# A change to a kernel

A Trainium2 kernel in raw Bass. Each change is traced through the code before it is run; then its result is given, and at the end why.

## The inputs

From the reference program:

~~~python
D_MODEL = 1024
BATCH = 1
SEQ = 512
DEPTH = 1
PLE_DIM = 256
MIX_WIDTH = D_MODEL
ATTN_WIDTH = MIX_WIDTH // 2
CONV_WIDTH = MIX_WIDTH - ATTN_WIDTH
V_DIM = 64
NOPE_DIM = 64
ROPE_DIM = 32
N_ATTN_HEADS = ATTN_WIDTH // V_DIM
Q_RANK = D_MODEL // 4
KV_RANK = D_MODEL // 4
N_CONV_GROUPS = 8
CONV_K = 3
IN_COLS = Q_RANK + KV_RANK + ROPE_DIM + 3 * CONV_WIDTH
D_FF = ((8 * D_MODEL // 3 + 255) // 256) * 256
ROPE_THETA = 10000.0
Q_BLOCK = 128
EPS = 1e-6
DEPTH_2 = 2
CHUNK = 64
N_MIXERS = 2
RET_HEADS = 4
RET_DK = D_MODEL // RET_HEADS
RET_DV = 2 * RET_DK
RET_QK = RET_HEADS * RET_DK
RET_VW = RET_HEADS * RET_DV
ROPE_BASE = 10000.0
ATT_HEADS = 16
ATT_DH = D_MODEL // ATT_HEADS
PAST_CHUNKS = 8
BAND_PAST = PAST_CHUNKS * CHUNK
BAND = (PAST_CHUNKS + 1) * CHUNK
MAX_REL = 256
REL_TABLE = MAX_REL + CHUNK
D_FF_2 = 4 * D_MODEL
_drawn_inputs = setup_inputs
def setup_inputs(seed=0):
    out = dict(first_inputs(seed))
    for name, value in second_inputs(seed + 1).items():
        if name != "x":
            out[name + "_2"] = value
    return out
def setup_inputs(seed=0):
    import zlib
    import numpy as np
    out = dict(_drawn_inputs(seed))
    spreads = {}
    factors = {'ple_norm': 3.065,
     'mix_norm_g_2': 4.024,
     'ret_gn_g_2': 8.0,
     'att_rel_bias_2': 8.0,
     'mlp_norm_g_2': 3.259}
    for name, (base, spread) in spreads.items():
        noise = np.random.default_rng([zlib.crc32(name.encode()), seed]).standard_normal(out[name].shape)
        drawn = base * np.exp(spread * noise) if base else spread * noise
        out[name] = __import__('jax').numpy.asarray(drawn.astype(out[name].dtype))
    for name, factor in factors.items():
        out[name] = (out[name] * factor).astype(out[name].dtype)
    return out
~~~

## The kernel

This version passes the check below. Parts that the changes do not touch are left out, as marked.

~~~python
from contextlib import ExitStack
import concourse.bass as bass
from concourse import mybir
F32 = mybir.dt.float32
F32R = mybir.dt.float32r
I32 = mybir.dt.int32
ALU = mybir.AluOpType
ACT = mybir.ActivationFunctionType
P = 128
S = 512
D = 1024
KD = D // P
CH = 2048
EPS = 1e-6
MASKED = -3.0e38
# ... lines 16 to 37 left out
MLP_GROUPS = 4
# ... lines 39 to 48 left out
    def __init__(self, prev, groups, iters=1):
        self.chunks, self.groups, self.iters = len(groups), sum(groups), iters
        self.upto = [sum(groups[:j]) for j in range(len(groups) + 1)]
        self.prev = prev
        self.chunk0, self.raw0, self.group0, self.pair0 = prev.end() if prev else (0, 0, 0, (0, 0))
        self.odd = self.group0 % 2
        self.pair = tuple((self.groups + (p == self.odd)) // 2 for p in (0, 1))
        assert iters == 1 or self.chunks % 2 == 0
        assert self.raw0 % 2 == self.chunk0 % 2
# ... lines 58 to 65 left out
    def chunk(self, j, i=0):
        return Chunk(self, j, i)
    def group(self, pos, i=0):
        return Group(self, pos, i)
class Chunk:
    def __init__(self, ph, j, i):
        self.slot = (ph.chunk0 + j) % 2
        self.number = ph.chunk0 + j + i * ph.chunks
        self.loads = ((ph.raw0 + j) // 2 + 1) * 16 + i * (ph.chunks // 2 * 16)
        self.early = isinstance(self.number, int) and self.number < 2
        first = isinstance(i, int) and i == 0 and j < 2 and ph.prev is not None
        self.raw_free = ph.prev.raw_free(j) if first else self.number - 1
        if j >= 2:
            self.two_before = ph.group0 + i * ph.groups + ph.upto[j - 1]
        elif j == 1 and not self.early:
            self.two_before = ph.group0 + i * ph.groups
        elif not self.early:
            self.two_before = ph.group0 - ph.prev.last_groups()
class Group:
    def __init__(self, ph, pos, i):
        self.pair = (pos + ph.odd) % 2
        self.done = ph.group0 + pos + 1 + i * ph.groups
        self.empty = (ph.pair0[self.pair] + pos // 2) * 2 + i * (2 * ph.pair[self.pair])
        self.virgin = isinstance(self.empty, int) and self.empty == 0
# ... lines 90 to 93 left out
class Mlp:
    BLOCKS, LOADS, UPS, TAKEN, PARTS = 11, 7, 4, 9, 12
    A11, A12, S3, M, A21, S1, S4 = range(4, 11)
    AT_ONCE = (S1, S4)
    Q1, Q7, Q6, Q2, Q4, Q5, Q3 = 1, 2, 3, 4, 5, 6, 8
    def __init__(self, prev, layer):
        self.prev, self.layer, self.first = prev, layer, MLP_GROUPS * layer
        self.chunk0, self.raw0, self.group0, self.pair0 = prev.end()
# ... lines 102 to 108 left out
    def ready(self, g, b, half):
        return self.chunk0 + 2 * (self.BLOCKS * g + b) + half + 1
    def done(self, g, b, half):
        return self.group0 + 2 * (self.BLOCKS * g + b) + half + 1
    def released(self, g, b, half):
# ... lines 114 to 118 left out
        before = divmod(n - 2, self.BLOCKS)
# ... lines 120 to 132 left out
    def taken(self, g, product):
        return (self.first + g) * self.TAKEN + product
    def part(self, g, n):
        return (self.first + g) * self.PARTS + n
    def sums(self, g, n):
        return (self.first + g) * 8 + n
# ... lines 139 to 153 left out
FFN_LAST = Phase(FFN, [1] * 10)
GATE = Phase(FFN_LAST, [1] * 4)
RET = Phase(GATE, [1, 1, 1, 1, 1, 1, 2, 2], RH)
MLP_A = Mlp(RET, 0)
ATT_ORDER = [(kind, g) for kind, g in zip("qkvqkvqkvqkvoooo", (0, 0, 0, 1, 1, 1, 2, 2, 2, 3, 3, 3, 0, 1, 2, 3))]
ATT = Phase(MLP_A, [4 if kind == "o" else 1 for kind, _ in ATT_ORDER])
# ... lines 160 to 166 left out
def pair_at(quarter):
    return divmod(quarter - ATT_FIRST, ATT_EVERY) if quarter >= ATT_FIRST else (-1, -1)
# ... lines 169 to 178 stand in the diff
N_MIX = Norm(None, 8, 8)
N_Q = Norm(N_MIX, 2, 2)
N_KV = Norm(N_Q, 2, 2)
N_CONVG = Norm(N_KV, 4, 4)
N_ATTG = Norm(N_CONVG, 4, 4)
N_POST = Norm(N_ATTG, 8, 0)
N_FFN = Norm(N_POST, 8, 8)
N_PLE = Norm(N_FFN, 8, 0, halves=True)
# ... lines 187 to 196 stand in the diff
 conv_ur conv_tap conv conv_out0 conv_out1 conv_read conv_inv att_weighed w_part kv_hi q_rope qr_hi qr_lo q_nope_hi r_squared ext_built mask_set
 pair_s pair_mx pair_nmx pair_exp pair_rs pair_p pair_t pair_hi pair_lo pair_pv pair_shift pair_o
 post_x o_zero ffn_hi ffn_lo ple_x ple_xhi ple_xlo ple_n ple_e
# ... lines 200 to 208 stand in the diff
        def sb(name, shape, dt=F32):
            return ctx.enter_context(nc.sbuf_tensor(name, shape, dt))
        s = {name: ctx.enter_context(nc.semaphore(name)) for name in SEMAPHORES}
        raw_ready = [s["raw_ready0"], s["raw_ready1"]]
# ... lines 213 to 217 left out
        hn_hi = sb("hn_hi", [P, KD, S], F32R)
        hn_lo = sb("hn_lo", [P, KD, S], F32R)
# ... lines 220 to 225 left out
        raw = sb("raw", [P, 2, CH])
# ... lines 227 to 230 left out
        tab = sb("tab", [P, 2, S])
        aux_at = nc.sbuf_base
        aux = sb("aux", [P, 4, S])
        ident = sb("ident", [P, P])
        ones_r = sb("ones_r", [P, P], F32R)
        ones = ones_r[:, :].bitcast(F32)
# ... lines 237 to 244 left out
        small = sb("small", [P, 5, 8])
        gain_pair = sb("gain_pair", [P, 2])
        rstd = sb("rstd", [P, S])
        ps = ctx.enter_context(nc.psum_tensor("ps", [P, 8, S], F32))
        ssq, sq, tmp, r_bc = scr[:, 0, :], scr[:, 1:3, :], scr[:, 3:5, :], scr[:, 5, :]
        sflat = scr[:, :, :].rearrange("p a b -> p (a b)")
        mx, nmx, sm, rs, r_col = (small[:, n, :] for n in range(5))
# ... lines 252 to 287 left out
        FFN_SPLIT = 2
# ... lines 289 to 291 left out
        GATE_SPLIT = 4
        GATE_ORDER = tuple(range(GATE_SPLIT, KD)) + tuple(range(GATE_SPLIT))
        gate_e_hi, gate_e_lo = hid_lo[:, 8:12, :], hid_lo[:, 12:16, :]
# ... lines 295 to 315 left out
        class Pair:
            scale = 1.0
            def __init__(self, p):
                self.p = self.nth = p
# ... lines 320 to 357 left out
        class TwoPair(Pair):
            negated = (7, 8)
            def __init__(self, p):
                self.p, self.group, self.half = p, p // 2, p % 2
                self.nth = ONE_PAIRS + p
                self.slot = 8 * (self.group % 2)
                self.other = ATT.group(ATT.upto[1 + (ATT_FIRST + ATT_EVERY * p) // 4])
                self.merged = p < ATT_PAIRS - 1
# ... lines 366 to 394 left out
        x_tok = o_buf[:, :, :].rearrange("p (t h) s -> p t (h s)", t=4)
        u_squared = x
# ... lines 397 to 413 left out
        def part_of(what, n):
# ... lines 415 to 418 left out
            if what == "b":
                return u_squared[:, 2 * n:2 * n + 2, 0:256], [ap[:, B21, rows, :] for ap in hid_blocks]
            return sum_of(what, n), [ap[:, T_AT[what], rows, :] for ap in hid_blocks]
        def sum_of(what, n):
# ... lines 423 to 428 stand in the diff
        def ret_score(j):
# ... lines 430 to 434 left out
        def _(sp):
# ... lines 436 to 473 left out
            sp.wait_ge(s["conv_out0"], 2)
            sp.wait_ge(s["conv_out1"], 2)
            sp.dma_start(aux[:, 2:4, :].rearrange("p a (b c) -> p (a b) c", b=2),
                         T["p"][0, 0].rearrange("(t p) c -> p t c", p=P)).then_inc(s["rows_in"], 16)
            for m in range(2, 4):
                load(WOUT.chunk(m), w_out[m], KD)
# ... lines 480 to 486 stand in the diff
                for j in range(pairs):
                    load(ph.chunk(2 * j, i), w_gate[g * 4 + j], KD)
                    load(ph.chunk(2 * j + 1, i), w_up[g * 4 + j], KD)
            down = T["w_down"][0, 0:2048, :].rearrange("(g k p) (m c) -> g m p k c", p=P, k=8, c=256)
# ... lines 491 to 515 left out
            def load_mlp(ml, aux_free, last):
# ... lines 517 to 522 left out
                for g in range(MLP_GROUPS):
# ... lines 524 to 529 left out
                    for half in range(2):
                        sp.dma_start(a21[:, half, :].rearrange("p (k c) -> p k c", k=2),
                                     w2[g, 0, 1, :, 2 * half:2 * half + 2, :]).then_inc(s["a21_in"], 16)
                    if g == 0:
                        sp.wait_ge(*aux_free)
                    else:
                        sp.wait_ge(s["w_lo_ready"], ml.ready(g - 1, ml.S4, 1))
# ... lines 537 to 543 stand in the diff
                    load_raw(g, 5, w2[g, 1, 0], 4)
                    load_raw(g, 6, w2[g, 1, 1], 4)
                    if g + 1 < MLP_GROUPS:
# ... lines 547 to 576 left out
        def _(pool):
# ... lines 578 to 632 left out
            before = (FFN_LAST.chunk0 + 6 - first) // 2
# ... lines 634 to 674 left out
        def _(pe):
# ... lines 676 to 691 left out
            def product(c, g, kt, cols, m0, act_hi, act_lo, act_wait=None, ks=None, start=True, stop=True):
                hi = w_hi[:, c.slot, 0:kt * cols].rearrange("p (k c) -> p k c", k=kt)
                lo = w_lo[:, c.slot, 0:kt * cols].rearrange("p (k c) -> p k c", k=kt)
                ks = ks or range(kt)
                if start:
                    group_empty(g)
                for k in ks:
                    if act_wait is not None:
                        act_wait(k)
                    for m in range(2):
                        at = slice((m0 + m) * P, (m0 + m) * P + P)
                        ins = three(ps[:, g.bank(m), :], hi[:, k, at], lo[:, k, at],
                                    act_hi[:, k, :], act_lo[:, k, :], start and k == ks[0], stop and k == ks[-1])
                if stop:
                    ins.then_inc(s["group_done"], 1)
                return ins
# ... lines 708 to 714 left out
            def stat_halves(norm, half, halves=sq_halves):
                pe.wait_ge(s["norm_acc"], norm.acc0 + norm.n + half)
                if half == 0:
                    pe.wait_ge(s["norm_ln"], norm.index)
                ins = pe.matmul(ps[:, 7, :], ones_r[:, :], halves[:, half, :],
                                start=half == 0, stop=half == 1, skip_group_check=True)
                if half:
                    ins.then_inc(s["norm_stat"], 1)
            def stat_columns(norm):
                pe.wait_ge(s["norm_acc"], norm.acc0 + norm.n - 1)
                for t in range(4):
                    ins = pe.matmul(ps[:, 6, t:t + 1], ssq[:, t * P:(t + 1) * P], ones[:, 0:1], start=True, stop=True)
                ins.then_inc(s["col_stat"], 1)
# ... lines 728 to 812 left out
            def pair_scores(a, tiles):
                p = a.p
                for t in tiles:
# ... lines 816 to 818 left out
                        pe.wait_ge(a.sem("mx"), 8 * a.nth + 2)
# ... lines 820 to 825 left out
                    last = len(parts[0]) - 1
# ... lines 827 to 837 left out
                pe.wait_ge(a.sem("mx"), 8 * a.nth + 2)
# ... lines 839 to 936 left out
            def ffn_new(k):
                pe.wait_ge(s["norm_lo"], N_FFN.out0 + FFN_ORDER.index(k) + 1)
# ... lines 939 to 941 left out
                    stat(N_FFN)
# ... lines 943 to 949 stand in the diff
                    for m in range(2):
                        at = slice(m * P, m * P + P)
                        ins = three(ps[:, 4 + m, :], hi[:, k, at], lo[:, k, at], ffn_e_hi[:, k, :], ffn_e_lo[:, k, :],
                                    k == 0, k == FFN_SPLIT - 1)
                ins.then_inc(s["apart_done"], 1)
# ... lines 955 to 982 left out
            def gate_product(m, ks, wait, start=True, stop=True):
                return product(GATE.chunk(m), GATE.group(m), KD, 256, 0, hn_hi, hn_lo, wait, ks, start, stop)
            def gate_new(k):
# ... lines 986 to 994 stand in the diff
                pe.wait_ge(s["gate_e_lo"], k + 1)
                for m in range(2):
                    at = slice(m * P, m * P + P)
                    ins = three(ps[:, 4 + m, :], hi[:, k, at], lo[:, k, at], gate_e_hi[:, k, :], gate_e_lo[:, k, :],
                                k == 0, k == GATE_SPLIT - 1)
            ins.then_inc(s["apart_done"], 1)
# ... lines 1001 to 1095 left out
                    pe.wait_ge(s["mlp_up_taken"], ml.ups(g, m - 2))
# ... lines 1097 to 1148 left out
            def mlp(ml, norm, kept, between=None):
                def in_second(k):
                    if k >= 4:
                        to_tokens(kept, k - 4)
                    if 3 <= k < 5:
                        stat_halves(norm, k - 3)
                def in_third(k):
                    if k < 4:
                        to_tokens(kept, 4 + k)
                for g in range(MLP_GROUPS):
                    for m in range(4):
                        mlp_up(ml, g, m, normed(norm) if (g, m) == (0, 0) else None,
                               {(0, 1): in_second, (0, 2): in_third}.get((g, m)))
                    if g:
                        pe.wait_ge(s["mlp_taken"], ml.taken(g - 1, ml.Q2))
                    else:
                        pe.wait_ge(s["x_copied"], kept + KD)
                    for b, act_block, bank, opens in PRODUCTS:
                        if b == ml.A12:
                            pe.wait_ge(s["mlp_up_taken"], ml.ups(g, 3))
                        if b == ml.M:
                            pe.wait_ge(s["mlp_taken"], ml.taken(g, ml.Q1))
                        if b == ml.A21:
                            pe.wait_ge(s["mlp_taken"], ml.taken(g, ml.Q7))
                        if b == ml.S1:
                            pe.wait_ge(s["mlp_taken"], ml.taken(g, ml.Q6))
                        mlp_product(ml, g, b, act_block, bank, opens,
                                    between if g == MLP_GROUPS - 1 and b == ml.S4 else None)
            def to_features(f):
                if f == 4:
                    pe.wait_ge(s["mlp_taken"], MLP_A.taken(MLP_GROUPS - 1, Mlp.Q5 + 1))
# ... lines 1180 to 1186 stand in the diff
            def late_features():
                for f in range(4, KD):
# ... lines 1189 to 1223 left out
            def att_new(k):
                if k in (6, 0):
                    for f in ((0, 1) if k == 6 else (2, 3)):
# ... lines 1227 to 1238 stand in the diff
                    a = PAIRS[p]
                    if phase == 0:
                        if a.half == 0:
                            pe.wait_ge(s["att_in_lo"], a.group * 4 + 4)
# ... lines 1243 to 1245 left out
                            pe.wait_ge(a.sem("mx"), 8 * a.nth + 2)
# ... lines 1247 to 1254 left out
                        pair_values(a, 0)
                        pair_transposes(a, 1)
# ... lines 1257 to 1263 stand in the diff
                act.wait_ge(raw_ready[c.slot], c.loads)
                if not c.early:
                    act.wait_ge(s["group_done"], c.two_before)
                act.activation(w_hi[:, c.slot, 0:columns], raw[:, c.slot, 0:columns], ACT.Copy)\
                    .then_inc(s["w_hi_ready"], 1)
# ... lines 1269 to 1288 left out
            def square(norm, t, src, into=sq):
                if t == 0:
                    if norm.index:
                        act.wait_ge(s["norm_stat"], norm.index)
                    act.activation(ssq, src, ACT.Square).then_inc(s["norm_sq"], 1)
                else:
                    used = norm.acc0 + max(0, t - 2)
# ... lines 1296 to 1307 stand in the diff
                    .then_inc(s["norm_ln"], 1)
                act.wait_ge(s["norm_ln"], norm.index + 1)
                act.activation(r, r, ACT.Exp, scale=-0.5).then_inc(s["norm_r"], 1)
            def hi_tile(norm, t, dst):
                before = N_MIX.split + (N_CONVG.split if norm is N_ATTG else 0)
                act.wait_ge(s["norm_tmp"], norm.out0 - before + t + 1)
# ... lines 1314 to 1334 left out
            def x_kept(f):
# ... lines 1336 to 1440 left out
            def pair_exps(a, b):
                act.wait_ge(a.sem("nmx"), 2 * a.nth + b + 1)
                for t in range(4):
                    col = slice(4 * b + t, 4 * b + t + 1)
                    act.activation(a.score_sb(b, t), a.score_sb(b, t), ACT.Exp, bias=nmx[:, col],
                                   accum_out=sm[:, col]).then_inc(a.sem("exp"), 1)
# ... lines 1447 to 1516 left out
            for m, following in enumerate((WOUT.chunk(2), WOUT.chunk(3), PROJ.chunk(0), None)):
# ... lines 1518 to 1521 left out
                for t in range(2):
                    act.wait_ge(pair_free[g.pair], g.freed(t))
                    square(N_POST, 2 * m + t, o_buf[:, 2 * m + t, :])
# ... lines 1525 to 1535 stand in the diff
            split(FFN.chunk(0))
            copy_e(0)
            rsqrt(N_POST, D)
# ... lines 1539 to 1558 left out
            def gate_up(ph, i, g_hid, pairs, first=False):
                for j in range(pairs):
# ... lines 1561 to 1576 left out
                    columns = 6 * 256 if ph is FFN_LAST and j == pairs - 1 else CH
# ... lines 1578 to 1597 left out
            for m in range(4):
                g = FFN_LAST.group(6 + m)
                group_ready(g)
                if m < 3:
                    split(FFN_LAST.chunk(8 + m), 6 * 256 if m < 2 else CH)
                for t in range(2):
                    act.wait_ge(pair_free[g.pair], g.freed(t))
# ... lines 1605 to 1611 stand in the diff
            split(FFN_LAST.chunk(11))
            rsqrt(N_FPOST, D)
            for n, t in enumerate(GATE_ORDER):
                if t == 0:
                    act.wait_ge(s["gate_old_done"], 1)
# ... lines 1617 to 1658 left out
            def values_hi(h):
                for t in range(4):
# ... lines 1661 to 1665 left out
                    act.activation(o_buf[:, 4 + t, :], ps[:, g.bank(t % 2), :], ACT.Copy, scale=r_col[:, t:t + 1],
                                   accum_out=sm[:, t:t + 1]).then_inc(pair_free[g.pair], 1)
# ... lines 1668 to 1670 left out
            def head(h, first=False, last=False):
                if not first:
# ... lines 1673 to 1679 stand in the diff
                        split(RET.chunk(n + 2, h))
# ... lines 1681 to 1730 left out
            def mlp(ml, norm, turned):
# ... lines 1732 to 1737 left out
                    act.wait_ge(s["mlp_up_taken"], ml.ups(g, m))
# ... lines 1739 to 1744 left out
                        act.wait_ge(s["mlp_sq"], ml.ups(g, n))
# ... lines 1746 to 1751 left out
                for g in range(MLP_GROUPS):
                    last = g == MLP_GROUPS - 1
# ... lines 1754 to 1786 left out
            split(ATT.chunk(0))
            def gained_back(n):
                f = ATT_X_ORDER[n]
# ... lines 1790 to 1811 stand in the diff
                if kind == "v":
                    group_ready(g)
                    for t in range(4):
                        at = slice((t % 2) * 256, (t % 2) * 256 + 256)
                        act.activation(token_parts(four, t)[0], ps[:, g.bank(t // 2), at].rearrange("p (h c) -> p h c", h=4),
                                       ACT.Copy, scale=r_col[:, t:t + 1]).then_inc(s["att_in_hi"], 1)
                elif kind != "o":
                    for m in range(2):
# ... lines 1820 to 1828 stand in the diff
            split(ATT.chunk(3))
            take(1)
            def pair_out_hi(p):
                if p == 5:
                    act.wait_ge(s["group_done"], ATT.group(ATT.upto[ATT_ORDER.index(("v", 3))]).done)
# ... lines 1834 to 1870 left out
            pair_out_hi(ATT_PAIRS - 1)
# ... lines 1872 to 1884 stand in the diff
                act.activation(r_col[:, t:t + 1], r_col[:, t:t + 1], ACT.Exp, scale=-0.5).then_inc(s["col_r"], 1)
            def token_scaled(t):
                act.wait_ge(s["fin_weighed"], 2 * t + 2)
# ... lines 1888 to 1903 stand in the diff
        def _(dve):
            def sums(norm, t, squares=sq):
                dve.wait_ge(s["norm_sq"], norm.sq0 + t + 1)
                if t >= 2:
                    dve.wait_ge(s["norm_acc"], norm.acc0 + t - 1)
                dve.tensor_tensor(ssq, ssq, squares[:, t % 2, :], ALU.add).then_inc(s["norm_acc"], 1)
                if norm.halves and t == norm.n - 1:
                    dve.wait_ge(s["norm_acc"], norm.acc0 + norm.n - 1)
                    halves = aux_halves if norm is N_PLE else sq_halves
                    dve.tensor_copy(halves[:, 0, :], ssq).then_inc(s["norm_acc"], 1)
                    dve.wait_ge(s["norm_acc"], norm.acc0 + norm.n)
                    dve.tensor_tensor(halves[:, 1, :], ssq, halves[:, 0, :].bitcast(F32), ALU.subtract)\
                        .then_inc(s["norm_acc"], 1)
# ... lines 1917 to 2096 left out
                                             ALU.max, mx[:, col:col + 1]).then_inc(a.sem("mx"), 1)
            def pair_negated(a, b):
                dve.wait_ge(a.sem("mx"), 8 * a.nth + a.negated[b])
# ... lines 2100 to 2212 left out
            dve.tensor_tensor(gain_pair[:, :], gains[:, at:at + 2], gains[:, then:then + 2], ALU.mult)\
                .then_inc(s["gain_pair"], 1)
            sums(N_POST, 1)
            mix_out(1)
            for f in range(2):
                dve.wait_ge(s["p_hi"], f + 1)
# ... lines 2219 to 2233 stand in the diff
            for t in range(4, 6):
                sums(N_POST, t)
# ... lines 2236 to 2256 left out
                dve.tensor_tensor(aux[:, 2 + m, :], ps[:, 4 + m, :], r_bc, ALU.mult).then_inc(s["apart_scaled"], 1)
# ... lines 2258 to 2264 left out
            def ffn(ph, i, g_hid, kt, next_norm=None):
# ... lines 2266 to 2274 left out
                            dve.tensor_tensor(sq[:, m, :], aux[:, 2 + m, :], r_bc, ALU.mult).then_inc(s["apart_sum"], 1)
# ... lines 2276 to 2299 left out
                for m in range(4):
                    g = ph.group(kt + m, i)
                    group_ready(g)
                    for t in range(2):
                        add_to(g, t, o_buf[:, 2 * m + t, :])
                        if next_norm and 2 * m + t >= 2:
# ... lines 2306 to 2314 stand in the diff
                                                     gate_e_hi[:, t, :].bitcast(F32), ALU.mult, ALU.subtract)\
                                .then_inc(s["gate_e_lo"], 1)
# ... lines 2317 to 2346 left out
                dve.tensor_tensor(aux[:, 2 + m, :], ps[:, 4 + m, :], r_bc, ALU.mult).then_inc(s["apart_scaled"], 1)
# ... lines 2348 to 2350 left out
                dve.tensor_tensor(aux[:, 2 + m, :], aux[:, m, :], aux[:, 2 + m, :], ALU.add).then_inc(s["apart_sum"], 1)
# ... lines 2352 to 2384 left out
            for n in range(4):
                at = slice(n * 512, n * 512 + 512)
                ins = dve.tensor_tensor(w_lo[:, c.slot, at], raw[:, c.slot, at], w_hi[:, c.slot, at].bitcast(F32),
                                        ALU.subtract)
            ins.then_inc(s["w_lo_ready"], 1)
# ... lines 2390 to 2396 stand in the diff
            dve.wait_ge(s["tab_scaled"], 2)
            dve.wait_ge(s["decay_in"], 16)
            def head(h, last_head=False):
                last = RET.group(1, h)
                dve.wait_ge(pair_free[last.pair], last.empty)
# ... lines 2402 to 2481 left out
            def mlp(ml, norm, kept, finish):
# ... lines 2483 to 2486 left out
                        dve.wait_ge(s["mlp_sq"], ml.ups(g, m) - 1)
# ... lines 2488 to 2492 left out
                    dve.tensor_tensor(lo_part, src, hi_part.bitcast(F32), ALU.subtract).then_inc(s["mlp_lo"], 1)
                def t3(g, n):
                    low_rows, high_rows = u_squared[:, 2 * n:2 * n + 2, 256:512], sum_of("t3", n)
                    dve.wait_ge(s["mlp_sq"], ml.ups(g, 2 + n))
                    dve.tensor_tensor(high_rows, high_rows, low_rows, ALU.subtract).then_inc(s["mlp_sum"], 1)
# ... lines 2498 to 2516 left out
                    dve.tensor_tensor(s3, s3, half_source(ml, g, ml.A21, half), ALU.add).then_inc(s["m_summed"], 1)
                def take(g, product, b, half, f, t, bank, op, tiles=slice(0, 2)):
                    dve.wait_ge(s["group_done"], ml.done(g, b, half))
                    before = ml.taken(g, product) - 1
# ... lines 2521 to 2523 left out
                    dve.tensor_tensor(o, o, ps[:, bank + tiles.start:bank + tiles.stop, :], op).then_inc(s["mlp_taken"], 1)
                dve.wait_ge(s["norm_r"], norm.index + 1)
                for g in range(MLP_GROUPS):
                    last = g == MLP_GROUPS - 1
# ... lines 2528 to 2569 left out
                    half_lo(ml, g, ml.S4, 0)
# ... lines 2571 to 2576 stand in the diff
                        half_lo(ml, g + 1, 0, 0)
                        half_lo(ml, g + 1, 0, 1)
                        take(g, ml.Q3, ml.S4, 0, 0, 1, X, ALU.add, slice(0, 1))
# ... lines 2580 to 2585 stand in the diff
                    dve.wait_ge(s["norm_hi"], N_ATT.out0 + n + 1)
                    dve.scalar_tensor_tensor(hn_lo[:, f, :], back_ps(f), gain("mix_norm_g_2", 8 + f),
                                             hn_hi[:, f, :].bitcast(F32), ALU.mult, ALU.subtract).then_inc(s["norm_lo"], 1)
# ... lines 2589 to 2595 stand in the diff
                    at = HALVES[half]
                    ins = dve.tensor_tensor(w_lo[:, c.slot, at], raw[:, c.slot, at], w_hi[:, c.slot, at].bitcast(F32),
                                            ALU.subtract)
                ins.then_inc(s["w_lo_ready"], 1)
                take_last(0)
                back_lo(0)
                back_lo(1)
# ... lines 2603 to 2630 stand in the diff
                    g = ATT.group(ATT.upto[j])
                    group_ready(g)
                    before = four * 4 + 2 * "qk".index(kind)
                    if before:
                        dve.wait_ge(s["att_in_lo"], before)
# ... lines 2636 to 2737 left out
            def to_end(take_last):
                def weighed(t, f):
                    at = slice(512 * f, 512 * f + 512)
# ... lines 2741 to 2756 stand in the diff
                    weighed(t, 0)
# ... lines 2758 to 2760 left out
                for t in range(2, 4):
                    weighed(t, 1)
                    take_last(t - 2)
                    dve.wait_ge(s["mlp_taken"], last + t - 1)
# ... lines 2765 to 2771 stand in the diff
        "ret_gn_g_2", "ret_w_out_2", "att_w_in_2", "att_rel_bias_2", "att_w_out_2", "mlp_norm_g_2",
# ... lines 2773 to 2776 left out
    half = ROPE // 2
# ... lines 2778 to 2809 left out
~~~

## The check

Each version is built for the chip and then run in the instruction-level simulator with its race detector on. The run must end, and the outputs must be finite and agree with the reference within bounds. A version can fail by a data race, a semaphore race, a deadlock, NaN or inf, wrong values, a read of memory that it has not written, or a refusal by the build. The simulator fills memory that was never written with NaN and refuses most reads of bytes that still belong to an earlier tile.

## Change 1, to the kernel above

~~~diff
--- before.py
+++ after.py
@@ -169,10 +169,10 @@
 MLP_B = Mlp(ATT, 1)
 ATT_X_ORDER = (4, 5, 6, 7, 0, 1, 2, 3)
 class Norm:
-    def __init__(self, prev, n, split, halves=False):
+    def __init__(self, prev, n, split, halves=False, by_tokens=False):
         self.n, self.split, self.halves = n, split, halves
-        self.added = n + 1 if halves else n - 1
-        self.index = prev.index + 1 if prev else 0
+        self.added = 0 if by_tokens else n + 1 if halves else n - 1
+        self.index = prev.index + (not by_tokens) if prev else 0
         self.sq0 = prev.sq0 + prev.n if prev else 0
         self.acc0 = prev.acc0 + prev.added if prev else 0
         self.out0 = prev.out0 + prev.split if prev else 0
@@ -187,10 +187,10 @@
 N_FPOST = Norm(N_PLE, 8, 0)
 N_RET = Norm(N_FPOST, 8, 8, halves=True)
 N_MLPA = Norm(N_RET, 8, 8, halves=True)
-N_ATT = Norm(N_MLPA, 8, 8, halves=True)
+N_ATT = Norm(N_MLPA, 0, 8, by_tokens=True)
 N_MLPB = Norm(N_ATT, 8, 8, halves=True)
 SEMAPHORES = """first_in0 first_in1 first_in2 first_in3 first_hi rows_in pos_in ident_in kr_in ext_in ext_out bias_in0
- bias_in1 bias_in2 bias_in3 decay_in ret_tab_in krep_done out_done raw_ready0 raw_ready1 w_hi_ready w_lo_ready group_done
+ bias_in1 bias_in2 bias_in3 decay_in tab_in krep_done out_done raw_ready0 raw_ready1 w_hi_ready w_lo_ready group_done
  pair_free0 pair_free1 memset_done gains_t gains_ready x_t x_copied p_t p_hi p_lo
  norm_sq norm_acc norm_stat norm_ln norm_r col_stat col_ln col_r norm_tmp norm_hi norm_lo
  angle sin_done table kr_hi kr_lo kr_done krope krope_hi krope_lo
@@ -200,9 +200,9 @@
  ret_part ret_tmp ret_qk_hi ret_qk_lo ret_v ret_v_hi ret_s ret_sd ret_s_hi ret_s_lo ret_pv ret_o
  ret_v_mean ret_v_lo ret_sq ret_acc ret_var ret_ln ret_rstd ret_ys ret_gate ret_y ret_y_hi ret_y_lo
  two_ohi two_olo
- gain_pair ffn_old_hi ffn_old_lo apart_done apart_scaled apart_sum gate_old_hi gate_old_lo gate_old_done gate_e_hi gate_e_lo gate_sig gate_read
- mlp_up_taken mlp_sq mlp_sum mlp_hi mlp_lo mlp_taken s3_in s3_added a21_in s1_added m_summed s4_added x_kept final_g_in
- att_in_hi att_in_lo tab_scaled ffn_silu ffn_part fin_sq fin_sum fin_weighed fin_left fin_right""".split()
+ gain_pair old_hi old_lo apart_done apart_scaled apart_sum gate_old_done gate_e_hi gate_e_lo gate_sig gate_read
+ mlp_up_taken mlp_sq mlp_sum mlp_hi mlp_lo mlp_taken s3_in s3_added a21_in s1_added m_summed s4_added
+ att_in_hi att_in_lo tab_scaled ffn_silu ffn_part token_sq token_sum r_diagonal r_spread r_row fin_weighed fin_left fin_right""".split()
 def build(nc, T, out):
     ext_rows = nc.dram_tensor("ext_rows", (H2, 64, EXT), F32, kind="Internal").ap()
     with ExitStack() as ctx:
@@ -423,6 +423,7 @@
             at = 2 * n + (4 if what in ("t3", "t2") else 0)
             half = slice(256, 512) if what in ("t3", "t1") else slice(0, 256)
             return u_squared[:, at:at + 2, half]
+        diagonal = tmp[:, 0, :]
         def back_ps(f):
             other = ATT.group(1).bank(0)
             return ps[:, {4: 4, 5: 5, 6: 6, 7: 7, 0: other, 1: other + 1, 2: 4, 3: 5}[f], :]
@@ -480,7 +481,7 @@
             load(PROJ.chunk(0), T["w_ple_proj"][0].rearrange("(k p) c -> p k c", p=P), 2)
             sp.wait_ge(s["norm_stat"], N_ATTG.index + 1)
             sp.wait_ge(s["att_weighed"], 4)
-            sp.dma_start(tab[:, :, :], T["c_ret_rope"]).then_inc(s["ret_tab_in"], 16)
+            sp.dma_start(tab[:, :, :], T["c_ret_rope"]).then_inc(s["tab_in"], 16)
             w_gate = T["w_gate"][0].rearrange("(k p) (m c) -> m p k c", p=P, c=256)
             w_up = T["w_up"][0].rearrange("(k p) (m c) -> m p k c", p=P, c=256)
             def load_ffn(ph, i, g, pairs):
@@ -537,7 +538,7 @@
                     sp.dma_start(s3_m_s4.rearrange("p (k c) -> p k c", k=4), w2[g, 1, 0]).then_inc(s["s3_in"], 16)
                     if g == 0 and last:
                         sp.dma_start(g_final, bass.AP(T["final_norm_g_2"].tensor, 0, [[0, P], [1, D]]))\
-                            .then_inc(s["final_g_in"], 16)
+                            .then_inc(s["tab_in"], 16)
                     for m in range(2, 4):
                         load_raw(g, m, w1[g, m], KD)
                     load_raw(g, 4, w2[g, 0, 0], 4)
@@ -943,7 +944,7 @@
             def ffn_first():
                 c = FFN.chunk(0)
                 chunk_ready(c)
-                pe.wait_ge(s["ffn_old_lo"], 2 * FFN_SPLIT)
+                pe.wait_ge(s["old_lo"], 2 * FFN_SPLIT)
                 product(c, FFN.group(0), KD, 256, 0, ffn_x_hi, ffn_x_lo, None, range(FFN_SPLIT), stop=False)
                 hi, lo = (ap[:, c.slot, :].rearrange("p (k c) -> p k c", k=KD) for ap in (w_hi, w_lo))
                 for k in range(FFN_SPLIT):
@@ -986,9 +987,9 @@
                 pe.wait_ge(s["ple_xlo"], GATE_ORDER.index(k) + 1)
             c = GATE.chunk(0)
             chunk_ready(c)
-            gate_product(0, range(GATE_SPLIT - 1), lambda k: pe.wait_ge(s["gate_old_lo"], k + 1), stop=False)
+            gate_product(0, range(GATE_SPLIT - 1), lambda k: pe.wait_ge(s["old_lo"], 2 * FFN_SPLIT + k + 1), stop=False)
             stat(N_FPOST)
-            gate_product(0, range(GATE_SPLIT - 1, GATE_SPLIT), lambda k: pe.wait_ge(s["gate_old_lo"], k + 1),
+            gate_product(0, range(GATE_SPLIT - 1, GATE_SPLIT), lambda k: pe.wait_ge(s["old_lo"], 2 * FFN_SPLIT + k + 1),
                          start=False, stop=False).then_inc(s["gate_old_done"], 1)
             hi, lo = (ap[:, c.slot, :].rearrange("p (k c) -> p k c", k=KD) for ap in (w_hi, w_lo))
             for k in range(GATE_SPLIT):
@@ -1180,7 +1181,7 @@
                 if f == 0:
                     pe.wait_ge(s["mlp_taken"], MLP_A.taken(MLP_GROUPS - 1, Mlp.Q3 + 1))
                 if f == 2:
-                    pe.wait_ge(s["x_kept"], 2)
+                    pe.wait_ge(s["x_copied"], 2 * KD + 2)
                 for t in range(4):
                     ins = pe.transpose(back_ps(f)[:, t * P:(t + 1) * P], x_tok[:, t, f * P:(f + 1) * P], ident[:, :])
                 ins.then_inc(s["x_t"], 1)
@@ -1227,12 +1228,14 @@
                         to_features(f)
                 pe.wait_ge(s["norm_lo"], N_ATT.out0 + ATT_X_ORDER.index(k) + 1)
             product(ATT.chunk(0), ATT.group(0), KD, 256, 0, hn_hi, hn_lo, att_new, ATT_X_ORDER)
-            pe.wait_ge(s["x_kept"], KD)
-            stat_columns(N_ATT)
-            for half in range(2):
-                stat_halves(N_ATT, half)
             chunk_ready(ATT.chunk(1))
-            product(ATT.chunk(1), ATT.group(1), KD, 256, 0, hn_hi, hn_lo)
+            pe.wait_ge(s["x_copied"], 2 * KD + 6)
+            for k in range(KD):
+                product(ATT.chunk(1), ATT.group(1), KD, 256, 0, hn_hi, hn_lo, None, [k], k == 0, k == KD - 1)
+                if k == 0:
+                    pe.wait_ge(s["x_copied"], 3 * KD)
+                    pe.wait_ge(s["r_diagonal"], 1)
+                    pe.matmul(ps[:, 7, :], ones[:, :], diagonal, start=True, stop=True).then_inc(s["r_spread"], 1)
             for quarter in range(ATT_QUARTERS):
                 p, phase = pair_at(quarter)
                 if 0 <= p < ATT_PAIRS:
@@ -1257,7 +1260,7 @@
                     if phase == 5:
                         pair_values(a, 1)
                 att_quarter(2 + quarter // 4, quarter % 4)
-            mlp(MLP_B, N_MLPB, 2 * KD)
+            mlp(MLP_B, N_MLPB, 3 * KD)
         @block.scalar
         def _(act):
             def split(c, columns=CH):
@@ -1296,12 +1299,17 @@
                     if used:
                         act.wait_ge(s["norm_acc"], used)
                     act.activation(into[:, t % 2, :], src, ACT.Square).then_inc(s["norm_sq"], 1)
-            def rsqrt_columns(nth, dim, columns=ps[:, 6, 0:4]):
-                act.wait_ge(s["col_stat"], nth + 1)
+            def rsqrt_columns(nth, dim, columns, what, count):
+                act.wait_ge(s[what], count)
                 act.activation(r_col[:, 0:4], columns, ACT.Ln, scale=1.0 / dim, bias=eps[:, 0:1])\
                     .then_inc(s["col_ln"], 1)
                 act.wait_ge(s["col_ln"], nth + 1)
                 act.activation(r_col[:, 0:4], r_col[:, 0:4], ACT.Exp, scale=-0.5).then_inc(s["col_r"], 1)
+            unused = raw[:, :, :].rearrange("p a (b c) -> p (a b) c", c=512)
+            def token_square(ml, t, f, taken, into):
+                act.wait_ge(s["mlp_taken"], ml.taken(MLP_GROUPS - 1, taken))
+                act.activation(into, x_tok[:, t, 512 * f:512 * f + 512], ACT.Square,
+                               accum_out=mx[:, 2 * t + f:2 * t + f + 1]).then_inc(s["token_sq"], 1)
             def rsqrt(norm, dim, r=r_bc):
                 act.wait_ge(s["norm_stat"], norm.index + 1)
                 act.activation(r, ps[:, 7, :], ACT.Ln, scale=1.0 / dim, bias=eps[:, 0:1])\
@@ -1525,11 +1533,11 @@
                 if m == 0:
                     for t in range(FFN_SPLIT):
                         act.activation(ffn_x_hi[:, t, :], x[:, t, :], ACT.Copy, scale=gain("ffn_pre_norm", t))\
-                            .then_inc(s["ffn_old_hi"], 1)
+                            .then_inc(s["old_hi"], 1)
                     act.wait_ge(s["gain_pair"], 1)
                     for t in range(FFN_SPLIT):
                         act.activation(ffn_e_hi[:, t, :], o_buf[:, t, :], ACT.Copy, scale=gain_pair[:, t:t + 1])\
-                            .then_inc(s["ffn_old_hi"], 1)
+                            .then_inc(s["old_hi"], 1)
                     for f in range(2):
                         act.wait_ge(s["p_t"], f + 1)
                         act.activation(hid_hi[:, f, :], ps[:, 4 + f, :], ACT.Copy).then_inc(s["p_hi"], 1)
@@ -1605,7 +1613,7 @@
                     square(N_FPOST, 2 * m + t, o_buf[:, 2 * m + t, :])
                 for t in range(GATE_SPLIT):
                     if m == 0:
-                        act.activation(hn_hi[:, t, :], x[:, t, :], ACT.Copy).then_inc(s["gate_old_hi"], 1)
+                        act.activation(hn_hi[:, t, :], x[:, t, :], ACT.Copy).then_inc(s["old_hi"], 1)
                     if m == 1:
                         act.activation(gate_e_hi[:, t, :], o_buf[:, t, :], ACT.Copy,
                                        scale=gain("ffn_post_norm", t)).then_inc(s["gate_e_hi"], 1)
@@ -1673,7 +1681,7 @@
                     split(RET.chunk(1, h))
                 for n in range(2):
                     if first and n == 0:
-                        rsqrt_columns(0, D)
+                        rsqrt_columns(0, D, ps[:, 6, 0:4], "col_stat", 1)
                         rsqrt(N_RET, D)
                     group_ready(RET.group(n, h))
                     if n or not first:
@@ -1790,22 +1798,24 @@
                 act.wait_ge(s["x_t"], 2 * KD + n + 1)
                 act.activation(hn_hi[:, f, :], back_ps(f), ACT.Copy, scale=gain("mix_norm_g_2", 8 + f))\
                     .then_inc(s["norm_hi"], 1)
-            def square_back(n):
-                act.wait_ge(s["x_kept"], n + 1)
-                square(N_ATT, n, x[:, ATT_X_ORDER[n], :])
+            spare = u_squared
+            def square_back(t, f, taken):
+                token_square(MLP_A, t, f, taken, spare[:, 2 * t + f, :])
+            for t in range(2):
+                for f in range(2):
+                    square_back(t, f, Mlp.Q4)
+            for t in range(2, 4):
+                square_back(t, 1, Mlp.Q5 + t - 2)
             for n in range(4):
                 gained_back(n)
-            for n in range(2):
-                square_back(n)
-            for n in range(4, 6):
-                gained_back(n)
-            for n in range(2, 4):
-                square_back(n)
-            for n in range(6, 8):
+            square_back(2, 0, Mlp.Q3)
+            square_back(3, 0, Mlp.Q3 + 1)
+            rsqrt_columns(1, D, sm[:, 0:4], "token_sum", 1)
+            for n in range(4, 8):
                 gained_back(n)
             split(ATT.chunk(1))
-            for n in range(4, 8):
-                square_back(n)
+            act.wait_ge(s["r_spread"], 1)
+            act.activation(r_bc, ps[:, 7, :], ACT.Copy).then_inc(s["r_row"], 1)
             def take(j):
                 kind, four = ATT_ORDER[j]
                 g, slot = ATT.group(ATT.upto[j]), 8 * (four % 2)
@@ -1820,9 +1830,6 @@
                         act.wait_ge(pair_free[g.pair], g.freed(m))
                         act.activation(hid_hi[:, slot + 2 * "qk".index(kind) + m, :], att_tmp[m], ACT.Copy)\
                             .then_inc(s["att_in_hi"], 1)
-            rsqrt_columns(1, D)
-            rsqrt(N_ATT, D)
-            act.wait_ge(s["col_r"], 2)
             split(ATT.chunk(2))
             take(0)
             group_ready(ATT.group(1))
@@ -1872,13 +1879,8 @@
             next_split(52)
             gained_x(N_MLPB, [ATT.group(ATT.groups - n) for n in (4, 3, 2, 1)], "mlp_norm_g_2", 8, MLP_B)
             mlp(MLP_B, N_MLPB, 3 * KD)
-            unused = raw[:, :, :].rearrange("p a (b c) -> p (a b) c", c=512)
-            def token_square(t, f, taken):
-                act.wait_ge(s["mlp_taken"], MLP_B.taken(MLP_GROUPS - 1, taken))
-                act.activation(unused[:, 2 * t + f, :], x_tok[:, t, 512 * f:512 * f + 512], ACT.Square,
-                               accum_out=mx[:, 2 * t + f:2 * t + f + 1]).then_inc(s["fin_sq"], 1)
             def token_rsqrt(t):
-                act.wait_ge(s["fin_sum"], t + 1)
+                act.wait_ge(s["token_sum"], 1 + t + 1)
                 act.activation(r_col[:, t:t + 1], sm[:, t:t + 1], ACT.Ln, scale=1.0 / D, bias=eps[:, 0:1])\
                     .then_inc(s["col_ln"], 1)
                 act.wait_ge(s["col_ln"], 3 + t)
@@ -1888,16 +1890,18 @@
                 act.wait_ge(s["col_r"], 3 + t)
                 act.activation(y_tok[:, t, 0:512], y_tok[:, t, 0:512], ACT.Copy, scale=r_col[:, t:t + 1])\
                     .then_inc(s["fin_left"], 1)
+            def square_at_end(t, f, taken):
+                token_square(MLP_B, t, f, taken, unused[:, 2 * t + f, :])
             for t in range(2):
-                token_square(t, 1, Mlp.Q4)
-                token_square(t, 0, Mlp.Q4)
+                square_at_end(t, 1, Mlp.Q4)
+                square_at_end(t, 0, Mlp.Q4)
             for t in range(2):
                 token_rsqrt(t)
             for t in range(2):
                 token_scaled(t)
             for t in range(2, 4):
-                token_square(t, 1, Mlp.Q5 + t - 2)
-                token_square(t, 0, Mlp.Q3 + t - 2)
+                square_at_end(t, 1, Mlp.Q5 + t - 2)
+                square_at_end(t, 0, Mlp.Q3 + t - 2)
                 token_rsqrt(t)
                 token_scaled(t)
         @block.vector
@@ -2219,15 +2223,15 @@
                 dve.tensor_tensor(hid_lo[:, f, :], ps[:, 4 + f, :], hid_hi[:, f, :].bitcast(F32),
                                   ALU.subtract).then_inc(s["p_lo"], 1)
             for t in range(FFN_SPLIT):
-                dve.wait_ge(s["ffn_old_hi"], t + 1)
+                dve.wait_ge(s["old_hi"], t + 1)
                 dve.scalar_tensor_tensor(ffn_x_lo[:, t, :], x[:, t, :], gain("ffn_pre_norm", t),
                                          ffn_x_hi[:, t, :].bitcast(F32), ALU.mult, ALU.subtract)\
-                    .then_inc(s["ffn_old_lo"], 1)
+                    .then_inc(s["old_lo"], 1)
             for t in range(FFN_SPLIT):
-                dve.wait_ge(s["ffn_old_hi"], FFN_SPLIT + t + 1)
+                dve.wait_ge(s["old_hi"], FFN_SPLIT + t + 1)
                 dve.scalar_tensor_tensor(ffn_e_lo[:, t, :], o_buf[:, t, :], gain_pair[:, t:t + 1],
                                          ffn_e_hi[:, t, :].bitcast(F32), ALU.mult, ALU.subtract)\
-                    .then_inc(s["ffn_old_lo"], 1)
+                    .then_inc(s["old_lo"], 1)
             for t in range(2, 4):
                 sums(N_POST, t)
             mix_out(2)
@@ -2306,9 +2310,9 @@
                             sums(next_norm, 2 * m + t - 1)
                     for t in range(GATE_SPLIT if next_norm else 0):
                         if m == 0:
-                            dve.wait_ge(s["gate_old_hi"], t + 1)
+                            dve.wait_ge(s["old_hi"], 2 * FFN_SPLIT + t + 1)
                             dve.tensor_tensor(hn_lo[:, t, :], x[:, t, :], hn_hi[:, t, :].bitcast(F32), ALU.subtract)\
-                                .then_inc(s["gate_old_lo"], 1)
+                                .then_inc(s["old_lo"], 1)
                         if m == 1:
                             dve.wait_ge(s["gate_e_hi"], t + 1)
                             dve.scalar_tensor_tensor(gate_e_lo[:, t, :], o_buf[:, t, :], gain("ffn_post_norm", t),
@@ -2390,7 +2394,7 @@
             for t in range(3, KD):
                 sums(N_RET, t)
             cos, sin = tab[:, 0, :], tab[:, 1, :]
-            dve.wait_ge(s["ret_tab_in"], 16)
+            dve.wait_ge(s["tab_in"], 16)
             dve.wait_ge(s["norm_r"], N_RET.index + 1)
             for table in (cos, sin):
                 dve.tensor_tensor(table, table, r_bc, ALU.mult).then_inc(s["tab_scaled"], 1)
@@ -2571,6 +2575,10 @@
                     take(g, ml.Q2, ml.A11, 1, 0, 0, Z, ALU.add)
                     take(g, ml.Q4, ml.A21, 1, 1, 0, Y, ALU.add)
                     half_lo(ml, g, ml.S4, 1)
+                    if last and ml is MLP_A:
+                        dve.wait_ge(s["w_lo_ready"], ml.ready(g, ml.S4, 1))
+                        for h in range(4):
+                            dve.memset(aux[0:64, h, 448:512], MASKED).then_inc(s["mask_set"], 1)
                     take(g, ml.Q5, ml.S1, 0, 1, 1, X, ALU.subtract, slice(0, 1))
                     take(g, ml.Q5 + 1, ml.S1, 1, 1, 1, X, ALU.subtract, slice(1, 2))
                     if not last:
@@ -2580,6 +2588,10 @@
                         take(g, ml.Q3 + 1, ml.S4, 1, 0, 1, X, ALU.add, slice(1, 2))
                     else:
                         finish(lambda n: take(g, ml.Q3 + n, ml.S4, n, 0, 1, X, ALU.add, slice(n, n + 1)))
+            def token_sum(t):
+                dve.wait_ge(s["token_sq"], 8 + 2 * t + 2)
+                dve.tensor_tensor(sm[:, t:t + 1], mx[:, 2 * t:2 * t + 1], mx[:, 2 * t + 1:2 * t + 2], ALU.add)\
+                    .then_inc(s["token_sum"], 1)
             def into_attention(take_last):
                 def back_lo(n):
                     f = ATT_X_ORDER[n]
@@ -2589,7 +2601,7 @@
                 def back_kept(n):
                     f = ATT_X_ORDER[n]
                     dve.wait_ge(s["x_t"], 2 * KD + n + 1)
-                    dve.tensor_copy(x[:, f, :], back_ps(f)).then_inc(s["x_kept"], 1)
+                    dve.tensor_copy(x[:, f, :], back_ps(f)).then_inc(s["x_copied"], 1)
                 c = ATT.chunk(0)
                 dve.wait_ge(s["w_hi_ready"], c.number + 1)
                 for half in range(2):
@@ -2603,28 +2615,27 @@
                 take_last(1)
                 back_lo(2)
                 back_lo(3)
+                dve.wait_ge(s["token_sq"], 8)
+                dve.tensor_tensor(sm[:, 0:4], mx[:, 0:8:2], mx[:, 1:8:2], ALU.add).then_inc(s["token_sum"], 1)
                 back_kept(0)
                 back_kept(1)
                 back_lo(4)
                 back_lo(5)
+                dve.wait_ge(s["col_r"], 2)
+                dve.tensor_tensor(diagonal.rearrange("p (t c) -> p t c", t=4),
+                                  ident[:, :].unsqueeze(1).to_broadcast([P, 4, P]),
+                                  r_col[:, 0:4].unsqueeze(2).to_broadcast([P, 4, P]), ALU.mult)\
+                    .then_inc(s["r_diagonal"], 1)
                 back_kept(2)
                 back_kept(3)
-                sums(N_ATT, 1)
                 back_kept(4)
                 back_kept(5)
                 back_lo(6)
                 back_lo(7)
-                for n in range(2, 4):
-                    sums(N_ATT, n)
-                for n in range(6, 8):
-                    back_kept(n)
-                    sums(N_ATT, n - 2)
-                for n in (6, 7):
-                    sums(N_ATT, n)
-                for h in range(4):
-                    dve.memset(aux[0:64, h, 448:512], MASKED).then_inc(s["mask_set"], 1)
+                back_kept(6)
+                back_kept(7)
             mlp(MLP_A, N_MLPA, KD, into_attention)
-            dve.wait_ge(s["norm_r"], N_ATT.index + 1)
+            dve.wait_ge(s["r_row"], 1)
             def scale(j):
                 kind, four = ATT_ORDER[j]
                 if kind in "qk":
@@ -2741,16 +2752,14 @@
                     dve.tensor_tensor(y_tok[:, t, at], x_tok[:, t, at], g_final[:, at], ALU.mult)\
                         .then_inc(s["fin_weighed"], 1)
                 def summed(t):
-                    dve.wait_ge(s["fin_sq"], 2 * t + 2)
-                    dve.tensor_tensor(sm[:, t:t + 1], mx[:, 2 * t:2 * t + 1], mx[:, 2 * t + 1:2 * t + 2], ALU.add)\
-                        .then_inc(s["fin_sum"], 1)
+                    token_sum(t)
                 def scaled_right(t):
                     dve.wait_ge(s["col_r"], 3 + t)
                     dve.wait_ge(s["fin_weighed"], 2 * t + 1)
                     dve.tensor_scalar(y_tok[:, t, 512:1024], y_tok[:, t, 512:1024], r_col[:, t:t + 1], None, ALU.mult)\
                         .then_inc(s["fin_right"], 1)
                 last = MLP_B.taken(MLP_GROUPS - 1, Mlp.Q5 + 1)
-                dve.wait_ge(s["final_g_in"], 16)
+                dve.wait_ge(s["tab_in"], 32)
                 dve.wait_ge(s["mlp_taken"], last)
                 for t in range(2):
                     weighed(t, 1)
@@ -2765,7 +2774,7 @@
                     weighed(t, 0)
                     summed(t)
                     scaled_right(t)
-            mlp(MLP_B, N_MLPB, 2 * KD, to_end)
+            mlp(MLP_B, N_MLPB, 3 * KD, to_end)
 _INS = ["x", "p", "positions", "mix_pre_norm", "w_in", "q_norm", "kv_norm", "w_uq", "w_ukv", "conv_w",
         "attn_group_norm", "conv_group_norm", "w_out", "mix_post_norm", "ffn_pre_norm", "w_gate", "w_up",
         "w_down", "ffn_post_norm", "w_ple_proj", "ple_norm", "w_ple_gate", "mix_norm_g_2", "ret_w_in_2",
~~~

### Trace

1. The hunks in order.
- `Norm`: gains `by_tokens`, which changes `added` and `index`.
- `N_ATT` becomes `Norm(N_MLPA, 0, 8, by_tokens=True)`.
- Semaphores: `ret_tab_in` and `final_g_in` become `tab_in`. The four old ffn/gate names become `old_hi` and `old_lo`. `x_kept` goes into `x_copied`, and `fin_sq`/`fin_sum` become `token_sq`/`token_sum`. New: `r_diagonal`, `r_spread`, `r_row`.
- `diagonal = tmp[:, 0, :]`.
- SP: two DMAs increment `tab_in`.
- PE: `ffn_first` and the gate wait on `old_lo`. `to_features(2)` waits on `x_copied`. The statistics of `N_ATT` become one matmul into bank 7 inside the product of chunk 1. MLP_B starts at `3 * KD`.
- ACT: `rsqrt_columns` is generalised, `token_square` is shared, squares go to `spare = u_squared`, and `r_bc` is a copy of bank 7. The waits beside `take(0)` are gone.
- DVE: `old_*` counts, the mask memset moved into `mlp`, a sum into `sm[:, 0:4]`, the diagonal product, no `sums(N_ATT, ...)`, a wait on `r_row`, and final counts.

2. Norm counters. `prev.index + (not by_tokens) if prev else 0` parses as the sum when `prev` exists. `N_ATT.index` equals `N_MLPA.index` and N_MLPB gets one more. `sq0` and `acc0` pass through unchanged because `n` and `added` are 0. `out0` still grows by 8, matching eight `norm_hi` and eight `norm_lo` increments. No printed line increments `norm_stat`, `norm_ln` or `norm_r` for N_ATT any more, so the N_MLPB thresholds match.

3. `old_hi`/`old_lo`. With FFN_SPLIT = 2, ACT makes 2+2 increments, then 4 in the gate. DVE waits 1, 2, 3, 4, then 5 to 8. DVE increments `old_lo` four times, then four more. PE waits 4, then `4 + k + 1` = 5..8. Each semaphore has one incrementing engine, so no other increment can meet a wait.

4. `tab_in`. The rope DMA gives 16, and the `g_final` DMA gives 32. Could the second fill the first wait? The Trainium skill warns of this for two DMAs in flight on one semaphore. The second is issued inside MLP_B's load (`g == 0 and last`), behind loads whose slots free only as RET and MLP_A products finish. RET needs `tab_scaled`, which follows the wait for 16. The two are never in flight together.

5. `x_copied`. MLP_A uses `kept = KD`, and PE waits `kept + KD` = 16 before its products. `back_kept` adds 8, reaching 24. Both `mlp(MLP_B, ...)` calls on PE and DVE move to `3 * KD` = 24. ACT's third argument was already 24, because it counts `x_t`. `to_features(2)` waits 18: f = 4 and 5 are out of banks 4 and 5, which f = 2 and 3 reuse.

6. Token squares. The last group's tail takes are Q2 = 4, Q4 = 5, Q5 = 6, 7 and Q3 = 8, 9. Tokens 0 and 1 are final at 5. Token 2's right half is final at 6 and token 3's at 7, and their left halves at 8 and 9. The ACT waits are Q4, `Q5 + t - 2`, `Q3` and `Q3 + 1`, so each matches. The count is 4+2+1+1 = 8, and DVE waits for `token_sq` 8. At the end `8 + 2 * t + 2` and `1 + t + 1` continue from there.

7. The squares' dump. `spare[:, 2 * t + f, :]` is `x`, which `back_kept` fills with the residual. Could a square land on a kept tile? DVE waits for `token_sq` 8 before `back_kept(0)`, so all eight dumps are finished. Could a dump hit activations still needed by the lower-part instructions? ACT's own reads come earlier on its queue, and the wait on Q4 likely covers them. The DVE reads are in lines left out, 2528 to 2569, which stand before the printed tail takes, and the wait on Q4 orders what precedes that take. The printed lines show no later reader.

8. Deadlock walk.
- ACT squares to count 6 (needs takes 5 to 7, all before `finish`), then `gained_back(0..3)`, whose transposes need only take 7.
- DVE does `take_last(0)`, `back_lo(0,1)`, `take_last(1)`, `back_lo(2,3)`, then waits for 8. ACT's two last squares need takes 8 and 9, both issued already.
- DVE gives `token_sum` 1; ACT computes `r_col` and goes to `gained_back(4)`.
- PE reaches k = 6 after `norm_lo` for f = 4 and 5, and transposes f = 0 and 1 once take 9 is in.
- DVE's `back_kept(0,1)` gives 18, so f = 2 and 3 are transposed at k = 0, before that tile's `norm_lo` wait.
- DVE waits `col_r` 2, which ACT gives before `gained_back(4)`.
- `back_lo(6,7)` follow `gained_back(6,7)`. The kept count reaches 24, and PE spreads. ACT waits for that only after `split(ATT.chunk(1))`, which PE needed.

No cycle.

9. Banks in chunk 1. Group 1's banks hold f = 0 and 1. They are free at `x_copied` 22 (kept 0..5 include f = 0 and 1), and their other readers precede the `norm_lo` waits of the chunk 0 product. `product` per k passes `k == 0` as start and `k == KD - 1` as stop, so each bank has one start, and `group_done` rises once. The interleaved matmul is in bank 7. The Trainium skill clears bits only in the written bank, so partial sums are safe. Bank 7 held f = 7: ACT and DVE gained reads are behind `norm_lo`, and the kept read is behind count 24.

10. Spread value. `diagonal[p, t*128+c] = ident[p,c] * r_col[p,t]`. Ones transposed times that gives `r_col[c,t]` in column `t*128+c` on every partition, which is the column order of the transposes. All operands are fp32 and 512 columns fill exactly one bank. DVE's two inputs both start at partition 0. `unsqueeze` and `to_broadcast` appear nowhere else in the printed lines; their shapes [P,4,P] agree with the output.

11. Removed `act.wait_ge(s["col_r"], 2)`. The Trainium skill says a same-engine read of a scalar just written can be stale (a ScalarE accumulator as `scale` included). Is `r_col` in take "v" unordered? ACT waits on `r_spread`, PE waited on `r_diagonal`, and DVE waited on `col_r` 2. The chain closes it. Likewise DVE's wait on `r_row` means PE has read `diagonal` before DVE can reuse `tmp`. The old `r_bc` readers on DVE precede `r_diagonal`.

12. `mx` and `sm`. DVE's sum reads `mx` after all eight accumulators. ACT's later `accum_out` into `sm` follows its own Ln read, with the r_spread chain between. Later DVE maxima follow the `r_row` wait.

13. Mask memset. It waits for `w_lo_ready` at `ml.ready(g, ml.S4, 1)`, the same threshold at which SP overwrites this area for the next group. The low part reads `w_hi`, so ACT's read of the same half was done too. It still gives four `mask_set` increments. The bias loads' addresses are left out; the old memset had no bias wait either, and `mask_set` is still what consumers can wait on.

14. Semaphores in total: four become two, two names vanish, three are new, and `final_g_in` merges with the table. The count does not rise. ACT's `def x_kept(f)` is a function whose body is left out.

15. Weighing. No fault was found in the counts, banks or cross-engine orders. The riskiest access is ACT dumping squares into `x`; `dve.wait_ge(s["token_sq"], 8)` before `back_kept(0)` closes it against the residual, and the `mlp_taken` waits against the earlier contents. Remaining doubt lies in left-out readers of `u_squared`, `aux` and the merged names. The forecast is a pass.

Verdict before the run: it passes the check (chance of passing: 82 in 100).

### Result

The version passed the check. It also gave the right result on a Trainium2 chip.

## Why change 1 passed

A near version failed with a data race:

~~~text
RaceCondition: Single-core race (core 0)
READ(small) without proper synchronization with prior op WRITE(small) which is Activation instruction #755, but this READ is only synchronized with Activation instructions through #754.
Prior Instruction I-11905 : ACT Activation wait:S[mlp_taken]>=35 out=[dt.float32@x_set+2048:[[4096, 128], [1, 512]], dt.float32@small_set+4:[[40, 128], [1, 1]]] in=[dt.float32@o_buf_set+2048:[[4096, 128], [1, 512]], 0, 1, 0] func=ActivationFunctionType.Square  update:S[token_sq]++1
[cut]
~~~

From that version to this one:

~~~diff
--- before.py
+++ after.py
@@ -1811,5 +1811,5 @@
             square_back(2, 0, Mlp.Q3)
             square_back(3, 0, Mlp.Q3 + 1)
-            rsqrt_columns(1, D, sm[:, 0:4], "token_sum", 4)
+            rsqrt_columns(1, D, sm[:, 0:4], "token_sum", 1)
             for n in range(4, 8):
                 gained_back(n)
@@ -1881,5 +1881,5 @@
             mlp(MLP_B, N_MLPB, 3 * KD)
             def token_rsqrt(t):
-                act.wait_ge(s["token_sum"], 4 + t + 1)
+                act.wait_ge(s["token_sum"], 1 + t + 1)
                 act.activation(r_col[:, t:t + 1], sm[:, t:t + 1], ACT.Ln, scale=1.0 / D, bias=eps[:, 0:1])\
                     .then_inc(s["col_ln"], 1)
@@ -2589,6 +2589,6 @@
                     else:
                         finish(lambda n: take(g, ml.Q3 + n, ml.S4, n, 0, 1, X, ALU.add, slice(n, n + 1)))
-            def token_sum(before, t):
-                dve.wait_ge(s["token_sq"], before + 2 * t + 2)
+            def token_sum(t):
+                dve.wait_ge(s["token_sq"], 8 + 2 * t + 2)
                 dve.tensor_tensor(sm[:, t:t + 1], mx[:, 2 * t:2 * t + 1], mx[:, 2 * t + 1:2 * t + 2], ALU.add)\
                     .then_inc(s["token_sum"], 1)
@@ -2616,6 +2616,6 @@
                 back_lo(2)
                 back_lo(3)
-                for t in range(4):
-                    token_sum(0, t)
+                dve.wait_ge(s["token_sq"], 8)
+                dve.tensor_tensor(sm[:, 0:4], mx[:, 0:8:2], mx[:, 1:8:2], ALU.add).then_inc(s["token_sum"], 1)
                 back_kept(0)
                 back_kept(1)
@@ -2753,5 +2753,5 @@
                         .then_inc(s["fin_weighed"], 1)
                 def summed(t):
-                    token_sum(8, t)
+                    token_sum(t)
                 def scaled_right(t):
                     dve.wait_ge(s["col_r"], 3 + t)
~~~

The easiest place to break is the DVE sum that reads the accumulator columns in `mx`. ACT does not square in token order. Its sequence of (t, f) is (0,0), (0,1), (1,0), (1,1), (2,1), (3,1), (2,0), (3,0). Token 2 is therefore complete only at `token_sq` 7, and token 3 at 8.

The near version ran `token_sum(0, t)`, waiting for `2 * t + 2`. For t = 2 that is 6, one short of square (2,0).

The message names that square. `mlp_taken` >= 35 is `MLP_A.taken(3, 8)` = 27 + 8, the wait for `Q3`. Input offset 2048 in `o_buf_set` is token 2, left half. Output offset 4 in `small_set` is column 2*2+0. The READ is likely the token 2 sum; its instruction is not printed.

This version has `dve.wait_ge(s["token_sq"], 8)` before one sum over all four tokens. At the end `8 + 2 * t + 2` is right, because there both halves of a token are squared before the next token's. `token_sum` now rises once in the middle, so ACT waits for 1, then `1 + t + 1`.

The deciding rule comes from code and message: a count orders a reader behind the increments it includes, in the producer's order, and not behind later ones.

The trace in hindsight. The forecast was right. Step 6 decided it with "4+2+1+1 = 8", and step 12 applied it to `mx`; neither noted that the order of the squares makes a per-token count unsafe.

Step 14 is false: "two names vanish". Only `x_kept` vanishes outright, since `final_g_in` was counted separately; nine names go and eight come, a net of one fewer.

Step 7 (earlier readers of `u_squared`), step 13 (who owns `aux`), step 4 (which call loads `g_final`) and part of step 5 (the PE call for MLP_A, what ACT's argument counts) rested on left-out lines. The pass settles these doubts for the simulator, and the chip run gave the right result once.

To carry over. When per-token results are summed behind one counting semaphore, write out the producer's issue order and check that each threshold includes the last increment belonging to the operands read.
